# A change to a kernel

A Trainium2 kernel in raw Bass. Each change is traced through the code before it is run; then its result is given, and at the end why.

## The inputs

From the reference program:

~~~python
D_MODEL = 2048
BATCH = 1
SEQ = 256
DEPTH = 1
CHUNK = 64
HEAD_DIM = 128
SWA_Q_HEADS = 8
SWA_KV_HEADS = 2
WINDOW = 128
WINDOW_CHUNKS = WINDOW // CHUNK
SB_HEADS = 8
SB_BLOCK = 128
DN_HEADS = 8
DN_CONV = 4
SWA_Q_W = SWA_Q_HEADS * HEAD_DIM
SWA_KV_W = SWA_KV_HEADS * HEAD_DIM
SB_W = SB_HEADS * HEAD_DIM
DN_W = DN_HEADS * HEAD_DIM
IN_WIDTHS = (SWA_Q_W, SWA_KV_W, SWA_KV_W,
             SB_W, SB_W, SB_W,
             3 * DN_W, DN_HEADS, DN_HEADS, DN_W,
             D_MODEL, D_MODEL, D_MODEL)
N_IN = sum(IN_WIDTHS)
N_GROUPS = 4
EXPERTS_PER_GROUP = 8
N_EXPERTS = N_GROUPS * EXPERTS_PER_GROUP
TOP_K = 2
D_EXPERT = 512
MOE_BLOCK = 128
PLE_DIM = 256
kernel_name = "hybrid_swa_stickbreak_gdn_hiermoe"
~~~

The reference program's inputs, by name, type and shape:

~~~text
x: float32 [1, 256, 2048]
p: float32 [1, 1, 256, 256]
mix_norm: float32 [1, 2048]
w_in: float32 [1, 2048, 14864]
swa_q_norm: float32 [1, 128]
swa_k_norm: float32 [1, 128]
swa_sinks: float32 [1, 8]
sb_q_norm: float32 [1, 128]
sb_k_norm: float32 [1, 128]
dn_conv: float32 [1, 4, 3072]
dn_a_log: float32 [1, 8]
dn_dt_bias: float32 [1, 8]
dn_out_norm: float32 [1, 128]
w_branch_a: float32 [1, 1024, 2048]
w_branch_b: float32 [1, 1024, 2048]
w_branch_c: float32 [1, 1024, 2048]
w_out: float32 [1, 2048, 2048]
ffn_norm: float32 [1, 2048]
w_group: float32 [1, 2048, 4]
b_group: float32 [1, 4]
w_router: float32 [1, 2048, 32]
b_router: float32 [1, 32]
w_e_gate: float32 [1, 32, 2048, 512]
w_e_up: float32 [1, 32, 2048, 512]
w_e_down: float32 [1, 32, 512, 2048]
ple_norm: float32 [1, 2048]
w_ple_gate: float32 [1, 2048, 2048]
w_ple_proj: float32 [1, 256, 2048]
~~~

## The kernel

This version passes the check below. Parts that the changes do not touch are left out, as marked.

~~~python
import concourse.bass as bass
from concourse import mybir
from contextlib import ExitStack
F32 = mybir.dt.float32
F32R = mybir.dt.float32r
I32 = mybir.dt.int32
ALU = mybir.AluOpType
ACT = mybir.ActivationFunctionType
AX = mybir.AxisListType
ds = bass.ds
P = 128
D = 2048
KT = D // P
S = 256
TT = S // P
CH = 64
NCH = S // CH
NH = 8
SWQ, SWK, SWV = 0, 1024, 1280
SBQ, SBK, SBV = 1536, 2560, 3584
DNQ, DNK, DNV, DNAB, DNZ = 4608, 5632, 6656, 7680, 7696
GATE = 8720
N_IN = GATE + 3 * D
NE, NG, EPG = 32, 4, 8
DE = 512
WIN = 32
NSLOT = 2 * S
PLE = 256
HS = P ** -0.5
EPS = 1e-6
BIG = 1e30
F_NGC, F_BETA, F_BEG, F_KD, F_SINK, F_CONV = 0, 2, 4, 6, 8, 9
NF = 21
SMALL = 20
EXP_LN_SET = 6
PAIRS, PRO = 4, 4
NG_U, NU = 72, 88
def gate_units(i):
    return range(4) if i == 0 else range(6 * i - 2, 6 * i + 2)
def branch_units(i):
    return range(6 * i + 8, 6 * i + 10) if i < 11 else range(70, 72)
def out_units(n):
    return range(NG_U + 4 * n, NG_U + 4 * n + 4)
FIRST = 17
TRANSPOSE_AT = (26, 44, 62, 73)
PL_PIECE = (0, 1, 3, 4)
CHUNK_BANK = (0, 1, 2, 3, 4, 5, 0, 1)
ACC_BANK = (6, 4, 2, 0)
CHUNK_ORDER = (0, 1, 4, 5, 2, 3, 6, 7)
def hybrid_trunk(nc, x, p, mix_norm, w_in, swa_q_norm, swa_k_norm, swa_sinks, sb_q_norm, sb_k_norm, dn_conv,
                 dn_a_log, dn_dt_bias, dn_out_norm, w_branch_a, w_branch_b, w_branch_c, w_out, ffn_norm, w_group,
                 b_group, w_router, b_router, w_e_gate, w_e_up, w_e_down, ple_norm, w_ple_gate, w_ple_proj, out):
    ctx = ExitStack()
    with ctx:
        def sb(name, shape, dt=F32):
            return ctx.enter_context(nc.sbuf_tensor(name, shape, dt))
        sems = {}
        base = {name: (group, i) for group, names in (
            ("pool_step", ("ab_zero", "iota", "ident", "consts")),
            ("pe_step", ("ksw_ss", "rows_bc", "abT", "vT", "ab_tok", "gc", "lT_mm", "logits", "pT_mm", "counts", "places", "slots")),
            ("act_step", ("x_rms0", "x_rms", "ksw_sq", "ksw_rt", "v_raw", "abT_sb", "vt_sw", "ab_sp", "gc_exp", "x1_rms", "gexps")),
            ("dve_step", ("eps", "rb", "kT_sw", "ab_v", "g", "gc_sb", "maxes", "chosen", "pT", "windows",
                          "jobs"))) for i, name in enumerate(names)}
        base.update(x3T_in=("xnT_in", 8))
        for b in range(PAIRS):
            base[f"ufull{b}"] = (f"full{b}", 16 * (1 + 2 * NH))
        base["u_hi"], base["u_lo"] = ("w_hi", PRO + 8 * NH), ("v_lo", 4 * NH + 2)
        for b in PL_PIECE:
            base[f"plfull{b}"] = (f"mfull{b}", 16 * (NE // 2 if b < 2 else NE))
        def sem(name):
            name = base.get(name, (name, 0))[0]
            if name not in sems:
                sems[name] = ctx.enter_context(nc.semaphore(name))
            return sems[name]
        def event(name, n):
            name, before = base.get(name, (name, 0))
            return sem(name), n + before
# ... lines 78 to 92 left out
        def tmp(n):
            for a in arenas:
                if a[1] + n <= a[2]:
                    a[1] += n
                    return a[0][:, a[1] - n:a[1]]
            raise MemoryError(n)
# ... lines 99 to 104 left out
        pT = tmp(384)
# ... lines 106 to 112 left out
        abw, abT = r_dn.rearrange("p (t n) -> p t n", t=KT), r_sw
# ... lines 114 to 132 left out
        ident, ones, nones, negL, upper = (sb(n, [P, P]) for n in ("ident", "ones", "nones", "negL", "upper"))
# ... lines 134 to 137 left out
        iota = sb("iota", [P, NSLOT + WIN])
# ... lines 139 to 154 left out
        selw = tail[:, 1408:1472].rearrange("p (t s) -> p t s", t=TT)
# ... lines 156 to 161 left out
        h_tok = hp[:, :].rearrange("p (t k c) -> p t k c", t=TT, k=KT)
# ... lines 163 to 189 left out
        NPL = 8
# ... lines 191 to 194 left out
        bank = [ctx.enter_context(nc.psum_tensor(f"bank{i}", [P, 512], F32)) for i in range(8)]
        BLOCKS = (slice(0, CH), slice(CH, P))
# ... lines 197 to 211 left out
        def tile_cols(s, h):
            return (DNQ, DNK, DNV, SBV, SBQ, SBK, DNZ, SWQ)[s] + h * P
# ... lines 214 to 216 left out
        def _(sp):
# ... lines 218 to 220 left out
            for s, c in enumerate((SWK, SWK + P, SWV, SWV + P)):
                sp.dma_start(slot[s], w_in_v[:, :, c:c + P]).then_inc(sem(f"full{s}"), 16)
            sp.wait_ge(*event("ab_zero", 1))
            small = [(abw[:, :, 0:16], w_in_v[:, :, DNAB:DNAB + 16]),
# ... lines 225 to 240 left out
            for s in range(8):
                sp.wait_ge(*event("tile_mm", s + 1))
                sp.dma_start(slot[s % PAIRS], w_in_v[:, :, ds(tile_cols(s, 0), P)]).then_inc(sem(f"full{s % PAIRS}"), 16)
            with sp.Fori(1, NH) as h:
                for s in range(8):
                    sp.wait_ge(*event("tile_mm", 8 * h + s + 1))
                    sp.dma_start(slot[s % PAIRS], w_in_v[:, :, ds(tile_cols(s, 1) + (h - 1) * P, P)])\
                        .then_inc(sem(f"full{s % PAIRS}"), 16)
            def unit_load(u):
                if u < PAIRS:
# ... lines 251 to 265 left out
                sp.dma_start(unit_slot[u % PAIRS], of).then_inc(sem(f"ufull{u % PAIRS}"), 16)
            def expert_piece(i, e, odd=0):
                if isinstance(e, int) and e == 0 and i < 2:
                    return sp.dma_start(m_flat[i], weu_v[:, ds(e, 1), i * 4096:i * 4096 + 4096])
                if isinstance(e, int) and e == 0 and i < 4:
                    return sp.dma_start(m_flat[i], weg_v[:, ds(e, 1), (i - 2) * 4096:(i - 2) * 4096 + 4096])
                if i < 2:
                    return sp.dma_start(m_flat[i + 6 * odd], weg_v[:, ds(e, 1), i * 4096:i * 4096 + 4096])
                if i < 4:
                    return sp.dma_start(m_flat[i + 6 * odd if i == 2 else i], weu_v[:, ds(e, 1), (i - 2) * 4096:(i - 2) * 4096 + 4096])
                return sp.dma_start(m_down[i - 4], wed_v[:, ds(e, 1), 2 * (i - 4):2 * (i - 4) + 2, :])
# ... lines 277 to 299 left out
            def blocks_before(e):
                return sp.value_load(jobs[0:1, 1, ds(e, 1)], min_val=1, max_val=64)
            def later_pieces(h, odd, skip_up=False):
                e = 2 * h + odd
                first = isinstance(h, int) and h == 0
                if not first:
                    before = blocks_before(e - 1)
                    for i in range(3):
                        if skip_up and i == 2:
                            continue
                        sp.wait_ge(*event(f"mused{i}", before))
                        expert_piece(i, e, odd).then_inc(sem(f"mfull{i + 6 * odd}"), 16)
                before = blocks_before(e)
                if first:
# ... lines 314 to 340 left out
        def _(pool):
# ... lines 342 to 351 left out
            pool.drain()
            pool.tensor_copy(iota[:], ioi).then_inc(sem("iota"), 1)
            sel_(out=ident[:], in_=ident[:], compare_op=ALU.not_equal, fill=1.0, base=0, pattern=[[-1, P]],
                 channel_multiplier=1).then_inc(sem("ident"), 1)
# ... lines 356 to 375 left out
            def lo(p, t):
                pool.wait_ge(*event("w_hi", t + 1))
                pool.tensor_tensor(wl[p][:], slot[p], wh[p][:], ALU.subtract).then_inc(sem("w_lo"), 1)
# ... lines 379 to 383 left out
            def lo_pieces(p, t):
                pool.wait_ge(*event("w_hi", t + 1))
                for k in range(0, KT, 4):
                    i = pool.tensor_tensor(wl[p][:, k:k + 4, :], slot[p][:, k:k + 4, :], wh[p][:, k:k + 4, :], ALU.subtract)
                i.then_inc(sem("w_lo"), 1)
# ... lines 389 to 399 left out
        def _(pe):
            mm = pe.matmul
            pe.wait_ge(*event("ident", 1))
            def transposes(src, ready, evac, base):
                for i in range(8):
                    t, k = i // 4, 4 * (i % 4)
                    if i % 4 == 0:
                        pe.wait_ge(*event(ready, base // 4 + t + 1))
                    if i >= 4:
                        pe.wait_ge(*event(evac, base + i - 3))
                    for j in range(4):
                        m = pe.transpose(bank[2 + i % 4][:, j * P:j * P + P], src(t, k + j), ident[:])
                    m.then_inc(sem(evac + "_in"), 1)
# ... lines 413 to 434 left out
            mm(bank[2][:], ones[:], sq_sb, start=True, stop=True).then_inc(sem("ksw_ss"), 1)
# ... lines 436 to 438 left out
            mm(bank[6][:, 0:60], ones[0:1, :], rows[0:1, 0:60], start=True, stop=True).then_inc(sem("rows_bc"), 1)
# ... lines 440 to 444 left out
            m.then_inc(sem("abT"), 1)
            pe.wait_ge(*event("v_raw", 1))
            for i in range(2 * TT):
                m = pe.transpose(bank[3][:, i * P:i * P + P], sq_dn[:, i * P:i * P + P], ident[:])
            m.then_inc(sem("vT"), 1)
            PIECES = ((0, 6), (6, 12), (12, 20), (20, 32))
            def wide(h, q, hold=None):
                s = q // 4
                p, to = s % PAIRS, bank[s % 2]
# ... lines 454 to 470 left out
            def mix(m, n, dense):
                for q in range(4):
                    dense(q)
                pe.wait_ge(*event("sb_sq", n))
                mm(bank[5][:], ones[:], sq_sb, start=True, stop=True).then_inc(sem("sb_ss"), 1)
                for t in range(TT):
                    m_ = pe.transpose(bank[2][:, t * P:t * P + P], raw_v[:, t * P:t * P + P], ident[:])
# ... lines 478 to 480 left out
                pe.wait_ge(*event("sb_rt", n))
                mm(bank[5][:], ones[:], sq_dn, start=True, stop=True).then_inc(sem("dn_ss"), 1)
                dense(5)
                pe.wait_ge(*event("dn_rt", n))
                pe.wait_ge(*event("sw_sq", n))
                mm(bank[5][:, 0:S], ones[:], sq_sw, start=True, stop=True).then_inc(sem("sw_ss"), 1)
                dense(6)
                dense(7)
# ... lines 489 to 528 left out
                for r in range(6):
# ... lines 530 to 551 left out
                    if r == 1:
# ... lines 553 to 555 left out
                        mm(bank[2][:, S + P:2 * S], v_sb[:, 1, :], am[:, S:3 * P], start=False, stop=True,
                           skip_group_check=True).then_inc(sem("sb_av"), 1)
                dense(19, lambda: (pe.wait_ge(*event("dn_T", n)), pe.wait_ge(*event("dn_n21", n))))
                for t in range(TT):
# ... lines 560 to 581 left out
                mm(bank[6][:, P:S], inv[:, 1, :], vb[:, P:S], start=True, stop=False)
                mm(bank[6][:, P:S], nwT, state, start=False, stop=True).then_inc(sem("dn_v"), 1)
                mm(bank[4][:, P:S], state, eG, start=True, stop=False)
                dense(26)
                dense(27)
                pe.wait_ge(*event("dn_vn", 2 * n))
                mm(bank[4][:, P:S], vn[:, P:S], attnT[:, P:S], start=False, stop=True).then_inc(sem("dn_o"), 1)
                dense(28)
                dense(29)
                dense(30)
                dense(31)
                pe.wait_ge(*event("dn_osq", n))
                mm(bank[5][:, 0:S], ones[:], sq_dn[:, 0:S], start=True, stop=True).then_inc(sem("dn_oss"), 1)
            pe.wait_ge(*event("kT_sw", 1))
            wide(0, 0)
            pe.wait_ge(*event("abT_sb", 1))
            pe.wait_ge(*event("rb", 1))
            for t in range(TT):
                m = mm(bank[6][:, 64 + 16 * t:80 + 16 * t], abT[:, t * P:t * P + P], ab_sel[:], start=True, stop=True)
            m.then_inc(sem("ab_tok"), 1)
            for q in range(1, 5):
                wide(0, q)
            pe.wait_ge(*event("g", 1))
            mm(bank[7][:, 0:16], cumc, gt[:, 4, :], start=True, stop=True)
            mm(bank[7][:, 16:32], sufc, gt[:, 4, :], start=True, stop=True).then_inc(sem("gc"), 1)
            def row_products(of):
                for g in range(4):
                    m = mm(bank[3 + g][:], ones[32 * g:32 * g + 32, :], of[32 * g:32 * g + 32, 0:512], start=True, stop=True)
                m.then_inc(sem("row_mm"), 1)
# ... lines 611 to 624 left out
            with pe.Fori(1, NH) as h:
                mix(h - 1, h, lambda q, hold=None: wide(h, q, hold))
            def unit(u, to, hi, lo, k0, first, last, a=0, b=24, hold=None):
                p = u % PAIRS
                steps = [(x_, w_, t, k) for x_, w_ in ((hi, uh), (lo, uh), (hi, ul)) for t in range(TT) for k in range(4)]
# ... lines 630 to 643 left out
            tok = lambda t: slice(t * P, t * P + P)
            def gate_unit(i, j, a=0, b=24, hold=None):
                unit(gate_units(i)[j], bank[2 * (i % 2):2 * (i % 2) + 2], lambda k, t: xh[:, k, tok(t)],
                     lambda k, t: xl[:, k, tok(t)], 4 * j, j == 0, j == 3, a, b, hold)
            def first_gates(q, hold=None):
                if q == 0:
                    pe.wait_ge(*event("raw", 8 * NH))
                if q == FIRST:
                    pe.wait_ge(*event("sb_out", NH))
                i, q0, n = (0, 0, FIRST) if q < FIRST else (1, FIRST, 32 - FIRST)
                at, end = 96 * (q - q0) // n, 96 * (q - q0 + 1) // n
                while at < end:
                    b = min(end, at // 24 * 24 + 24)
                    gate_unit(i, at // 24, at % 24, b - at // 24 * 24, hold if b == end else None)
                    at = b
            mix(NH - 1, NH, first_gates)
            def gate(i):
                if i >= 2:
                    pe.wait_ge(*event("gsig", 2 * i - 2))
                for j in range(4):
                    gate_unit(i, j)
            def branch(i):
                b = i % 3
                if i == 11:
                    pe.wait_ge(*event("mT_lo", 6))
                elif i >= 1:
                    pe.wait_ge(*event("prod", 2 * i))
                if i < 3:
                    pe.wait_ge(*event("o_hi", b + 1))
                    pe.wait_ge(*event("o_lo", b + 1))
                for j in range(2):
                    unit(branch_units(i)[j], bank[6:8] if i in (0, 11) else bank[4:6], lambda k, t: oh[:, b, k, tok(t)],
                         lambda k, t: ol[:, b, k, tok(t)], 4 * j, j == 0, j == 1)
            def merged_transposes(n):
                for t in range(TT):
                    pe.wait_ge(*event("merging", 6 * n + 5 + t))
                    if n:
                        pe.wait_ge(*event("mT_lo", 2 * n - 1 + t))
                    for j in range(4):
                        m = pe.transpose(bank[6 + t][:, j * P:j * P + P], macc[t][:, j * P:j * P + P], ident[:])
                    m.then_inc(sem("mT_in"), 1)
# ... lines 685 to 690 left out
            def x1_transposes(n):
                for t in range(TT):
                    pe.wait_ge(*event("x1", 2 * n + t + 1))
                    if n:
                        pe.wait_ge(*event("x1T", 2 * n - 1 + t))
                    for j in range(4):
                        m = pe.transpose(bank[4 + t][:, j * P:j * P + P], x_tok[:, t, (4 * n + j) * P:(4 * n + j) * P + P], ident[:])
                    m.then_inc(sem("x1T_in"), 1)
            def part_logits(n):
                pe.wait_ge(*event("x1T", 2 * n + 2))
                for k in range(4):
                    m = mm(bank[6][0:NG + NE, 0:S], wr[:, 4 * n + k, :], x1T[n % 2][:, k, :], start=(n + k == 0),
                           stop=(n == 2 and k == 3))
                if n == 2:
                    m.then_inc(sem("lT_mm"), 1)
                else:
                    m.then_inc(sem("lT_part"), 1)
# ... lines 708 to 724 left out
            for t in range(TT):
                pe.wait_ge(*event("x1T", 7 + t))
                logits = bank[7][:, t * 36:t * 36 + 36]
                mm(logits, lT[:, t * P:t * P + P], ident[0:NG + NE, 0:NG + NE], start=True, stop=False)
                for k in range(4):
                    m = mm(logits, x1T[1][:, k, t * P:t * P + P], wr[:, 12 + k, :], start=False, stop=(k == 3))
            m.then_inc(sem("logits"), 1)
            pe.wait_ge(*event("p_in", 32))
            for j in range(2):
                for t in range(TT):
                    m = pe.transpose(bank[0][:, (2 * j + t) * P:(2 * j + t) * P + P], pin[:, t, j * P:j * P + P], ident[:])
            m.then_inc(sem("pT_mm"), 1)
            pe.wait_ge(*event("chosen", 1))
            O = rt[:, 6]
            mm(bank[6][0:NE, 128:256], O[:, 0, :], ones[:], start=True, stop=False)
            mm(bank[6][0:NE, 128:256], O[:, 1, :], ones[:], start=False, stop=True).then_inc(sem("counts"), 1)
            mm(bank[7][:, 0:32], upper[:], O[:, 0, :], start=True, stop=False, skip_group_check=True)
            mm(bank[7][:, 32:64], upper[:], O[:, 1, :], start=False, stop=False, skip_group_check=True)
            mm(bank[7][:, 32:64], ones[:], O[:, 0, :], start=False, stop=False, skip_group_check=True)
            pe.wait_ge(*event("windows", 1))
            for t in range(TT):
                m = mm(bank[7][:, t * 32:t * 32 + 32], cntb, upper[0:NE, 0:NE], start=False, stop=(t == 1),
                       skip_group_check=True)
            m.then_inc(sem("places"), 1)
            mm(bank[2][:, 0:32], cntb, upper[0:NE, 0:NE], start=True, stop=True)
            mm(bank[2][:, 32:64], nwb, upper[0:NE, 0:NE], start=True, stop=True)
            mm(bank[2][:, 64:96], nwb, ident[0:NE, 0:NE], start=True, stop=True).then_inc(sem("slots"), 1)
            def combine(v, t):
                if t == 0:
                    pe.wait_ge(*event("y", v))
                pe.wait_ge(*event("x2", 2 * v - 1 + t))
                for j in range(4):
                    m = mm(bank[4 + j][:], swT[32 * j:32 * j + 32, t, :], ysb[32 * j:32 * j + 32, :], start=True, stop=True)
                return m
            def window(v, gate_full, full, odd, first=False):
                at = (2, 3, 0, 1) if first else (0, 1, 2, 3)
                pe.wait_ge(*event("selw", v))
                pe.wait_ge(*event("hidden", v))
                for t in range(TT):
                    for j in range(4):
                        m = mm(bank[0][32 * j:32 * j + 32, :], selw[:, t, :], h_rows[:, t, 512 * j:512 * j + 512],
                               start=(t == 0), stop=(t == 1))
                m.then_inc(sem("xg_mm"), 1)
                combine(v, 0).then_inc(sem("c_mm"), 1)
                pe.wait_ge(*event("xg", v))
                for q in range(4):
                    m = pe.transpose(bank[1][:, q * P:q * P + P], xg[:, q * P:q * P + P], ident[:])
                m.then_inc(sem("xw_mm"), 1)
                pe.wait_ge(*event("xw", v))
                for i, b in ((0, 0), (1, 0), (2, 1), (3, 1)):
                    piece, n = (at[i] + 6 * odd, gate_full) if i < 3 else (at[i], full)
                    pe.wait_ge(*event(f"mfull{piece}", n))
                    for k in range(8):
                        for j in range(4):
                            m = mm(bank[b][32 * j:32 * j + 32, 0:P], xw[:, 8 * (i % 2) + k, :],
                                   m_gu[piece][:, k, j * P:j * P + P], start=(i % 2 == 0 and k == 0),
                                   stop=(i % 2 == 1 and k == 7))
                            if i == 2 and k == 0 and j == 0:
                                m.then_inc(sem(f"mused{at[1]}"), 1)
                    if i == 1:
                        m.then_inc(sem("gate_mm"), 1)
                        combine(v, 1).then_inc(sem("c_mm"), 1)
                    elif i == 3:
                        m.then_inc(sem("up_mm"), 1)
                    else:
                        m.then_inc(sem(f"mused{at[i]}"), 1)
                pe.wait_ge(*event("sw", v))
                for t in range(TT):
                    m = pe.transpose(bank[2][:, t * P:t * P + P], sw[:, t, :], ident[:])
                    if t == 0:
                        m.then_inc(sem(f"mused{at[3]}"), 1)
                m.then_inc(sem("swT_mm"), 1)
                pe.wait_ge(*event("swT", v))
                pe.wait_ge(*event("hidden", v + 1))
                pe.transpose(bank[2][:, S:S + P], hh, ident[:]).then_inc(sem("hT_mm"), 1)
                pe.wait_ge(*event("hidT", v))
                for i in range(2):
                    pe.wait_ge(*event(f"mfull{4 + i}", full))
                    for a in range(2):
                        for j in range(4):
                            c = 2 * i + a
                            m = mm(bank[3][32 * j:32 * j + 32, :], hT[:, 32 * c:32 * c + 32],
                                   m_down[i][:, 0, a, j * 512:j * 512 + 512], start=(c == 0), stop=(c == 3))
                    if i == 1:
                        m.then_inc(sem("y_mm"), 1)
                    else:
                        m.then_inc(sem("mused4"), 1)
            def expert(h, odd):
                e = 2 * h + odd
                gate_full, full = (h + 1) * 16, (e + 1) * 16
                first = isinstance(h, int) and e == 0
                w0 = 0 if first else pe.value_load(jobs[0:1, 1, ds(e, 1)], min_val=0, max_val=64)
                more = pe.value_load(jobs[0:1, 0, ds(e, 1)], min_val=0, max_val=7)
                with pe.Fori(0, more + 1) as w:
                    window(w0 + w + 1, gate_full, full, odd, first)
            def ple_part(n):
                for t in range(TT):
                    for j in range(2):
                        m = mm(bank[t][:], kT_sw[:, j, t * P:t * P + P], wpp[:, j, ds(n * 512, 512)],
                               start=(j == 0), stop=(j == 1))
                m.then_inc(sem("pple_mm"), 1)
            pe.wait_ge(*event("jobs", 1))
            pe.wait_ge(*event("h_tok", 2))
            pe.wait_ge(*event("wpp_in", 16))
            expert(0, 0)
            expert(0, 1)
            expert(1, 0)
            expert(1, 1)
            with pe.Fori(2, 6) as h:
                for odd in range(2):
                    expert(h, odd)
                ple_part(h - 2)
            with pe.Fori(6, NE // 2) as h:
                for odd in range(2):
                    expert(h, odd)
            more = pe.value_load(jobs[0:1, 0, NE - 1:NE], min_val=0, max_val=7)
            w0 = pe.value_load(jobs[0:1, 1, NE - 1:NE], min_val=0, max_val=64)
            def last_rows(i):
                t, j = i // 4, i % 4
                if i >= 6:
                    pe.wait_ge(*event("x3_lo", i - 5))
                mm(bank[CHUNK_BANK[i]][:], swT[32 * j:32 * j + 32, t, :], ysb[32 * j:32 * j + 32, :], start=True, stop=True)\
                    .then_inc(sem("last_mm"), 1)
            def chunk_T(i):
                t, j = i // 4, i % 4
                pe.wait_ge(*event("x2_last", i + 1))
                for k in range(4):
                    m = pe.transpose(bank[CHUNK_BANK[i]][:, k * P:k * P + P],
                                     x_tok[:, t, (4 * j + k) * P:(4 * j + k) * P + P], ident[:])
                m.then_inc(sem("x3T_in"), 1)
            def ple_mm(u, t, product, ks=range(8), first=False, last=False):
                x_, w_ = ((x3h, plh[u % 2]), (x3l, plh[u % 2]), (x3h, pll[u % 4]))[product]
                for k in ks:
                    m = mm(bank[ACC_BANK[u // 2] + t][:], x_[:, 8 * (u % 2) + k, t * P:t * P + P], w_[:, k, :],
                           start=(first and k == 0), stop=(last and k == 7))
                return m
            pe.wait_ge(*event("y", w0 + more + 2))
            pe.wait_ge(*event("x2", 2 * (w0 + more) + 3))
            for i in range(6):
                last_rows(i)
# ... lines 865 to 902 left out
        def bc(ap, shape):
            return ap.to_broadcast(shape)
        @block.scalar
        def _(act):
            def f(out, in_, func, **kw):
                return act.activation(out, in_, func, **kw)
            def load_exp_ln():
                act.add_instruction(mybir.InstLoadActFuncSet(act_func_set_id=EXP_LN_SET, name=nc.get_next_instruction_name(),
                                                             engine=mybir.EngineType.Activation))
            def inverse_root(to, of, scale):
                f(to, of, ACT.Ln, scale=scale, bias=epsb[:, 0:1])
                act.drain()
                return f(to, to, ACT.Exp, scale=-0.5)
# ... lines 916 to 922 left out
            def hi(h, s):
                p, before = s % PAIRS, 0 if isinstance(h, int) and h < 0 else 1 + 2 * h + s // PAIRS
                act.wait_ge(*event(f"full{p}", 16 * (before + 1)))
                f(wh[p][:], slot[p], ACT.Copy).then_inc(sem("w_hi"), 1)
            def x_hi(t):
                for k in range(0, KT, 4):
                    act.wait_ge(*event("xnT", 4 * t + k // 4 + 1))
                    f(xh[:, k:k + 4, t * P:t * P + P], xnT[:, k:k + 4, t * P:t * P + P], ACT.Copy).then_inc(sem("x_hi"), 1)
# ... lines 931 to 937 left out
            f(sq_sb, bank[0][:], ACT.Square).then_inc(sem("ksw_sq"), 1)
            act.wait_ge(*event("ksw_ss", 1))
            inverse_root(r_sb, bank[2][:], 1.0 / P).then_inc(sem("ksw_rt"), 1)
            act.wait_ge(*event("tile_mm", 4))
            f(sq_dn, bank[1][:], ACT.Copy).then_inc(sem("v_raw"), 1)
            hi(0, 0)
            act.wait_ge(*event("abT", 1))
            f(abT, bank[7][:, 0:S], ACT.Copy).then_inc(sem("abT_sb"), 1)
            act.wait_ge(*event("vT", 1))
            f(vt_sw, bank[3][:].rearrange("p (g n) -> p g n", g=2), ACT.Copy).then_inc(sem("vt_sw"), 1)
            hi(0, 1)
# ... lines 949 to 960 left out
            def decay_rows(g):
                act.wait_ge(*event("row_mm", 1))
                t, hq = g // 2, g % 2
                f(Gb[:, 4 * hq:4 * hq + 4, t * P:t * P + P], bank[3 + g][:].rearrange("p (h n) -> p h n", h=4), ACT.Copy)\
                    .then_inc(sem("Gb"), 1)
            def mix(n, evac, hi, sigmoid_conv):
# ... lines 967 to 1015 left out
                act.wait_ge(*event("sw_prT", n))
                f(pT, bank[4][:, 0:384], ACT.Copy).then_inc(sem("sw_pT"), 1)
                hi(5)
                for r in range(5):
# ... lines 1020 to 1052 left out
            def conv_sig(n):
                act.wait_ge(*event("dn_conv", n))
                f(ex, cv, ACT.Sigmoid).then_inc(sem("dn_sig"), 1)
# ... lines 1056 to 1064 left out
            def unit_hi(u):
                act.wait_ge(*event(f"ufull{u % PAIRS}", 16 * (u // PAIRS + 1)))
                f(uh[u % PAIRS], unit_slot[u % PAIRS], ACT.Copy).then_inc(sem("u_hi"), 1)
            def sig(i):
                act.wait_ge(*event("unit_mm", gate_units(i)[3] + 1))
                if i:
                    act.wait_ge(*event("merging", 2 * i))
                for t in range(TT):
                    f(esig[t], bank[2 * (i % 2) + t][:], ACT.Sigmoid).then_inc(sem("gsig"), 1)
            def merged_hi(n):
                for t in range(TT):
                    act.wait_ge(*event("mT_in", 2 * n + t + 1))
                    f(mh[:, 4 * n:4 * n + 4, t * P:t * P + P], bank[6 + t][:].rearrange("p (k n) -> p k n", k=4), ACT.Copy)\
                        .then_inc(sem("mT_hi"), 1)
            def x1_squares(n):
                for t in range(TT):
                    act.wait_ge(*event("x1", 2 * n + t + 1))
                    f(ysb, x_tok[:, t, n * 512:n * 512 + 512], ACT.Square,
                      accum_out=sm[:, 4 * t + n:4 * t + n + 1])
                    act.drain()
            def o_hi(b):
                f(oh[:, b, :, :], outs[:, b, :, :], ACT.Copy).then_inc(sem("o_hi"), 1)
# ... lines 1087 to 1100 left out
            x1_squares(2)
            act.wait_ge(*event("lT_mm", 1))
            f(lT, bank[6][0:NG + NE, 0:S], ACT.Copy).then_inc(sem("lT"), 1)
            x1_squares(3)
# ... lines 1105 to 1109 left out
            for t in range(TT):
                f(h_tok[:, t, :, :], x_tok[:, t, :].rearrange("p (c k) -> p k c", k=KT), ACT.Copy,
                  scale=rs2[:, 4 + t:5 + t]).then_inc(sem("h_tok"), 1)
            act.wait_ge(*event("maxes", 1))
            f(rsm[:, 8, :], rsm[:, 7, :], ACT.Exp)
            for t in range(TT):
                f(lg[:, t, 0:NG], lg[:, t, 0:NG], ACT.Exp, bias=rsm[:, 6, t:t + 1], accum_out=rsm[:, 9, t:t + 1])
            act.drain().then_inc(sem("gexps"), 1)
            def window(v):
                act.wait_ge(*event("gate_mm", v))
                f(eg, bank[0][:, 0:P], ACT.Sigmoid).then_inc(sem("gate_sig"), 1)
                act.wait_ge(*event("swT_mm", v))
                f(swT, bank[2][:, 0:S].rearrange("p (t n) -> p t n", t=TT), ACT.Copy).then_inc(sem("swT"), 1)
                act.wait_ge(*event("hT_mm", v))
                f(hT, bank[2][:, S:S + P], ACT.Copy).then_inc(sem("hidT"), 1)
                act.wait_ge(*event("y_mm", v))
                f(ysb, bank[3][:], ACT.Copy).then_inc(sem("y"), 1)
# ... lines 1127 to 1132 left out
            def chunk_hi(i):
                t, j = i // 4, i % 4
                act.wait_ge(*event("x3T_in", i + 1))
                f(x3h[:, 4 * j:4 * j + 4, t * P:t * P + P], bank[CHUNK_BANK[i]][:].rearrange("p (k n) -> p k n", k=4), ACT.Copy)\
                    .then_inc(sem("x3_hi"), 1)
            def ple_hi(q):
                u, half = q // 2, q % 2
                if half == 0:
                    act.wait_ge(*event(f"plfull{PL_PIECE[u % 4]}", 16 * (u // 4 + 1)))
                    if u >= 2:
                        act.wait_ge(*event("plh_used", u - 1))
                        act.wait_ge(*event("p_lo", u - 1))
                for k in range(4 * half, 4 * half + 4):
                    i = f(plh[u % 2][:, k, :], pl_slot[u % 4][:, k, :], ACT.Copy,
                          scale=ngp[:, 8 * (u % 2) + k:8 * (u % 2) + k + 1])
                i.then_inc(sem("p_hi"), 1)
# ... lines 1149 to 1177 left out
        def _(dve):
            tt, ts, stt = dve.tensor_tensor, dve.tensor_scalar, dve.scalar_tensor_tensor
            def nxt():
                dve.drain()
# ... lines 1182 to 1189 left out
            def x_norm(t):
                dve.wait_ge(*event("x_rms" if t else "x_rms0", 1))
                ts(x_n[:, t, :], x_tok[:, t, :], rs2[:, 4 + t:5 + t], None, ALU.mult).then_inc(sem("x_n"), 1)
# ... lines 1193 to 1204 left out
            def lo(p, t):
                dve.wait_ge(*event("w_hi", t + 1))
                tt(wl[p][:], slot[p], wh[p][:], ALU.subtract).then_inc(sem("v_lo"), 1)
# ... lines 1208 to 1226 left out
            g_ = lambda i: tth(gt[:, i, :])
            tt(g_(0), ab_psum[:, :, 0:8], bc(rb[:, 0:8].unsqueeze(1), [P, TT, 8]), ALU.add).then_inc(sem("ab_v"), 1)
            dve.wait_ge(*event("ab_sp", 1))
            stt(g_(2), g_(0), 0.0, g_(1), ALU.max, ALU.add)
            ts(gt[:, 5, :], gt[:, 5, :], 1.0, None, ALU.add)
            nxt()
            stt(g_(4), g_(2), -1.0, bc(gt[:, 3, 0:8].unsqueeze(1), [P, TT, 8]), ALU.mult, ALU.mult).then_inc(sem("g"), 1)
            dve.reciprocal(head[:, F_BETA:F_BETA + 2, :], g_(5))
            dve.wait_ge(*event("gc", 1))
            dve.tensor_copy(gt[:, 6:8, :].rearrange("p i n -> p (i n)"), bank[7][:, 0:32]).then_inc(sem("gc_sb"), 1)
            nxt()
# ... lines 1238 to 1245 left out
            def add_halves(s, h):
                to = (raw_dn[:, 0, 3:], raw_dn[:, 1, 3:], raw_dn[:, 2, 3:], raw_v, raw_sb[:, 0, :], raw_sb[:, 1, :],
                      raw_z, raw_sw)[s]
                dve.wait_ge(*event("tile_mm", 8 * h + s + PRO + 1))
                dve.tensor_reduce(to, bank[s % 2][:].rearrange("p (a n) -> p n a", a=2), AX.X, ALU.add).then_inc(sem("raw"), 1)
            def row_diag(i):
                tt((cv, ex)[i][:, 0:512].rearrange("p (h n) -> p h n", h=4),
                   bc(bank[2][:, i * P:i * P + P].unsqueeze(1), [P, 4, P]), bc(ab_sel[:, 0:4].unsqueeze(2), [P, 4, P]),
                   ALU.mult).then_inc(sem("row_diag"), 1)
            def neg_beta(g):
                t, hq = g // 2, g % 2
                tt(nBb[:, 4 * hq:4 * hq + 4, t * P:t * P + P], bank[3 + g][:].rearrange("p (h n) -> p h n", h=4),
                   bc(nmask.unsqueeze(1), [P, 4, P]), ALU.mult)
# ... lines 1259 to 1286 left out
            def silu(n):
                dve.wait_ge(*event("dn_sig", n))
                tt(cv, cv, ex, ALU.mult).then_inc(sem("dn_silu"), 1)
            def mix(n, next_tap, next_silu, lo, evac):
# ... lines 1291 to 1302 left out
                G = Gb[:, one, :].rearrange("p a s -> p (a s)")
# ... lines 1304 to 1309 left out
                dve.wait_ge(*event("sw_rt", n))
                stt(q_sw, raw_sw, gains[:, 6:7], r_sw, ALU.mult, ALU.mult).then_inc(sem("sw_q"), 1)
                dve.wait_ge(*event("sb_ln", n))
                stt(sp, bank[3][:, 0:384], 0.0, za, ALU.max, ALU.add)
                nxt()
                spd = sp.rearrange("p (b n) -> p b n", b=3)[:, 0:3:2, :]
                tt(spd, spd, bc(upper[:].unsqueeze(1), [P, 2, P]), ALU.mult).then_inc(sem("sb_sp"), 1)
                lo(3)
                evac(1)
# ... lines 1319 to 1323 left out
                nxt()
                ts(sm[:, 2:4], sm[:, 0:2], hs[:, F_SINK:F_SINK + 1], -1.0, ALU.max, ALU.mult).then_inc(sem("sw_max"), 1)
                dve.wait_ge(*event("dn_dec", n))
                dve.wait_ge(*event("dn_kk", n))
# ... lines 1328 to 1345 left out
                ts(smx[:, 0:P], smx[:, 0:P], sm[:, 10:11], None, ALU.mult)
                ts(smx[:, P:3 * P], smx[:, P:3 * P], sm[:, 11:12], None, ALU.mult).then_inc(sem("sw_pr"), 1)
                evac(2)
                lo(4)
# ... lines 1350 to 1403 left out
            def unit_lo(u):
                dve.wait_ge(*event("u_hi", u + 1))
                tt(ul[u % PAIRS], unit_slot[u % PAIRS], uh[u % PAIRS], ALU.subtract).then_inc(sem("u_lo"), 1)
            def o_lo(b):
                dve.wait_ge(*event("o_hi", b + 1))
                tt(ol[:, b, :, :], outs[:, b, :, :], oh[:, b, :, :], ALU.subtract).then_inc(sem("o_lo"), 1)
# ... lines 1410 to 1424 left out
            def merged_lo(n):
                for t in range(TT):
                    dve.wait_ge(*event("mT_hi", 2 * n + t + 1))
                    tt(ml[:, 4 * n:4 * n + 4, t * P:t * P + P], bank[6 + t][:].rearrange("p (k n) -> p k n", k=4),
                       mh[:, 4 * n:4 * n + 4, t * P:t * P + P], ALU.subtract).then_inc(sem("mT_lo"), 1)
            def x1_add(n):
                dve.wait_ge(*event("unit_mm", out_units(n)[3] + 1))
                dve.wait_ge(*event("x_in", 16))
                for t in range(TT):
                    o = x_tok[:, t, n * 512:n * 512 + 512]
                    tt(o, o, bank[2 * (n % 2) + t][:], ALU.add).then_inc(sem("x1"), 1)
            def x1_evac(n):
                for t in range(TT):
                    dve.wait_ge(*event("x1T_in", 2 * n + t + 1))
                    if n == 2:
                        dve.wait_ge(*event("lT_part", 1))
                    if n == 3:
                        dve.wait_ge(*event("lT_part", 2))
                    tt(x1T[n % 2][:, :, t * P:t * P + P], bank[4 + t][:].rearrange("p (k n) -> p k n", k=4),
                       bc(ngr[:, 4 * n:4 * n + 4].unsqueeze(2), [P, 4, P]), ALU.mult).then_inc(sem("x1T"), 1)
            unit_lo(10)
            o_lo(2)
# ... lines 1447 to 1460 left out
            x1_evac(3)
            dve.wait_ge(*event("logits", 1))
            R = lambda i: rsm[:, i, :]
            b8 = lambda i, w: bc(rsm[:, i, :].unsqueeze(2), [P, TT, w])
# ... lines 1465 to 1491 left out
            nxt()
            def first_max(m, first, one_hot, scratch):
                dve.tensor_reduce(R(m), el, AX.X, ALU.max)
                nxt()
                tt(scratch, el, b8(m, NE), ALU.is_equal)
                nxt()
                tt(scratch, scratch, bc(desc[:, NG:].unsqueeze(1), [P, TT, NE]), ALU.mult)
                nxt()
                dve.tensor_reduce(R(first), scratch, AX.X, ALU.max)
                nxt()
                tt(one_hot, bc(desc[:, NG:].unsqueeze(1), [P, TT, NE]), b8(first, NE), ALU.is_equal)
                nxt()
# ... lines 1504 to 1506 left out
            nxt()
            first_max(4, 5, oh2, rt[:, 5])
            tt(R(7), R(4), R(2), ALU.subtract).then_inc(sem("maxes"), 1)
            O = rt[:, 6]
            tt(O, oh1, oh2, ALU.add).then_inc(sem("chosen"), 1)
            dve.wait_ge(*event("pT_mm", 1))
            dve.tensor_copy(kT_sw[:].rearrange("p j s -> p (j s)"), bank[0][:]).then_inc(sem("pT"), 1)
            dve.wait_ge(*event("counts", 1))
            dve.tensor_copy(cntb, bank[6][0:NE, 128:256])
            nxt()
            tt(cmp8[:], bc(cntb[:, 0:1], [NE, 8]), thr[:], ALU.is_gt)
            nxt()
            dve.tensor_reduce(thr[:, 0:1], cmp8[:], AX.X, ALU.add)
            nxt()
            ts(nwb, bc(thr[:, 0:1], [NE, P]), 1.0, None, ALU.add).then_inc(sem("windows"), 1)
            dve.wait_ge(*event("gexps", 1))
            ts(R(10), R(8), 1.0, None, ALU.add)
            nxt()
            tt(R(10), R(10), R(9), ALU.mult)
            nxt()
            dve.reciprocal(R(11), R(10))
            nxt()
            tt(R(12), R(11), R(8), ALU.mult)
            nxt()
            tt(rt[:, 7], oh1, b8(11, NE), ALU.mult)
            tt(rt[:, 8], oh2, b8(12, NE), ALU.mult)
            nxt()
            tt(posw[:, 2:4, :], rt[:, 7], rt[:, 8], ALU.add)
            dve.wait_ge(*event("places", 1))
            pos = bank[7][:, 0:64].rearrange("p (t e) -> p t e", t=TT)
            stt(rt[:, 9], pos, 1.0, O, ALU.add, ALU.mult)
            nxt()
            ts(posw[:, 0:2, :], rt[:, 9], 1.0, None, ALU.subtract).then_inc(sem("hidden"), 1)
            dve.wait_ge(*event("slots", 1))
            dve.tensor_copy(jobs[0:1, 2, :], bank[2][0:1, 0:32])
            dve.tensor_copy(jobs[0:1, 1, :], bank[2][0:1, 32:64])
            ts(jobs[0:1, 0, :], bank[2][0:1, 64:96], 1.0, None, ALU.subtract).then_inc(sem("jobs"), 1)
            dve.engine_nop().then_inc(sem("x2"), 1)
            nxt()
            def projected(n):
                dve.wait_ge(*event("pple_mm", n + 1))
                for t in range(TT):
                    dve.tensor_copy(pple[:, t, ds(n * 512, 512)], bank[t][:])
            def add(v, t):
                dve.wait_ge(*event("c_mm", 2 * v - 1 + t))
                for j in range(4):
                    o = x_tok[:, t, j * 512:j * 512 + 512]
                    i = tt(o, o, bank[4 + j][:], ALU.add)
                i.then_inc(sem("x2"), 1)
            def window(v, c):
                for t in range(TT):
                    i = ts(selw[:, t, :], iota[:, ds(c, WIN)], pw[:, t:t + 1], None, ALU.is_equal)
                i.then_inc(sem("selw"), 1)
                dve.wait_ge(*event("xg_mm", v))
                dve.tensor_copy(xg, bank[0][:]).then_inc(sem("xg"), 1)
                dve.wait_ge(*event("xw_mm", v))
                tt(xw.rearrange("p (j q) s -> p q j s", j=4), bank[1][:].rearrange("p (q j s) -> p q j s", q=4, j=4),
                   bc(ngf[:].rearrange("p (j q) -> p q j", j=4).unsqueeze(3), [P, 4, 4, WIN]), ALU.mult)\
                    .then_inc(sem("xw"), 1)
                add(v, 0)
                dve.wait_ge(*event("gate_sig", v))
                tt(eg, eg, bank[0][:, 0:P], ALU.mult)
                for t in range(TT):
                    i = ts(sw[:, t, :].rearrange("p (j s) -> p j s", j=4), bc(iota[:, ds(c, WIN)].unsqueeze(1), [P, 4, WIN]),
                           pw[:, t:t + 1], pw[:, 2 + t:3 + t], ALU.is_equal, ALU.mult)
                i.then_inc(sem("sw"), 1)
                nxt()
                dve.wait_ge(*event("up_mm", v))
                tt(hh, eg, bank[1][:, 0:P], ALU.mult).then_inc(sem("hidden"), 1)
                add(v, 1)
            def expert(e):
                if not isinstance(e, int):
                    w0 = dve.value_load(jobs[0:1, 1, ds(e, 1)], min_val=0, max_val=64)
                    c0 = dve.value_load(jobs[0:1, 2, ds(e, 1)], min_val=0, max_val=NSLOT)
                else:
                    w0 = c0 = 0
                more = dve.value_load(jobs[0:1, 0, ds(e, 1)], min_val=0, max_val=7)
                dve.tensor_copy(pw[:], posw[:, :, ds(e, 1)].rearrange("p a e -> p (a e)"))
                nxt()
                with dve.Fori(0, more + 1) as w:
                    c = nc.s_assert_within(c0 + w * WIN, 0, NSLOT, skip_runtime_bounds_check_because=
                                           "a window starts before its expert's last slot")
                    window(w0 + w + 1, c)
            expert(0)
            with dve.Fori(1, 4) as e:
                expert(e)
            with dve.Fori(2, 6) as h:
                expert(2 * h)
                expert(2 * h + 1)
                projected(h - 2)
            with dve.Fori(12, NE) as e:
                expert(e)
            def chunk_add(i):
                t, j = i // 4, i % 4
                o = x_tok[:, t, j * 512:j * 512 + 512]
                dve.wait_ge(*event("last_mm", i + 1))
                tt(o, o, bank[CHUNK_BANK[i]][:], ALU.add).then_inc(sem("x2_last"), 1)
            def chunk_lo(i):
                t, j = i // 4, i % 4
                hi = x3h[:, 4 * j:4 * j + 4, t * P:t * P + P]
                dve.wait_ge(*event("x3_hi", CHUNK_ORDER.index(i) + 1))
                tt(x3l[:, 4 * j:4 * j + 4, t * P:t * P + P], bank[CHUNK_BANK[i]][:].rearrange("p (k n) -> p k n", k=4), hi,
                   ALU.subtract).then_inc(sem("x3_lo"), 1)
            def ple_lo(u):
                for k in range(8):
                    if k % 4 == 0:
                        dve.wait_ge(*event("p_hi", 2 * u + k // 4 + 1))
                    i = stt(pll[u % 4][:, k, :], pl_slot[u % 4][:, k, :], ngp[:, 8 * (u % 2) + k:8 * (u % 2) + k + 1],
                            plh[u % 2][:, k, :], ALU.mult, ALU.subtract)
                i.then_inc(sem("p_lo"), 1)
# ... lines 1617 to 1624 left out
            def result(n):
                for t in range(TT):
                    c = slice(n * 512, n * 512 + 512)
                    dve.wait_ge(*event("ple_sig", 2 * n + t + 1))
                    tt(pe_e[t], pe_e[t], pple[:, t, c], ALU.mult)
                    nxt()
                    tt(x_tok[:, t, c], x_tok[:, t, c], pe_e[t], ALU.add).then_inc(sem("result"), 1)
# ... lines 1632 to 1638 left out
_INS = ["x", "p", "mix_norm", "w_in", "swa_q_norm", "swa_k_norm", "swa_sinks", "sb_q_norm", "sb_k_norm", "dn_conv",
# ... lines 1640 to 1642 left out
def kernel(**inputs):
# ... lines 1644 to 1648 left out
    for name in _INS:
        a = _np.ascontiguousarray(inputs[name])
        arrays[f"in_{name}"] = a
        args.append(nc.dram_tensor(f"in_{name}", a.shape, mybir.dt.from_np(a.dtype), kind="ExternalInput").ap())
    args.append(nc.dram_tensor("out_0", (1, S, D), F32, kind="ExternalOutput").ap())
# ... lines 1654 to 1657 left out
~~~

## The check

Each version is built for the chip and then run in the instruction-level simulator with its race detector on. The run must end, and the outputs must be finite and agree with the reference within bounds. A version can fail by a data race, a semaphore race, a deadlock, NaN or inf, wrong values, a read of memory that it has not written, or a refusal by the build. The simulator fills memory that was never written with NaN and refuses most reads of bytes that still belong to an earlier tile.

## Change 1, to the kernel above

~~~diff
--- before.py
+++ after.py
@@ -57,7 +57,7 @@
         sems = {}
         base = {name: (group, i) for group, names in (
             ("pool_step", ("ab_zero", "iota", "ident", "consts")),
-            ("pe_step", ("ksw_ss", "rows_bc", "abT", "vT", "ab_tok", "gc", "lT_mm", "logits", "pT_mm", "counts", "places", "slots")),
+            ("pe_step", ("ksw_ss", "rows_bc", "abT", "vT", "ab_tok", "gc", "lT_mm", "logits", "pT_mm", "counts", "ranks", "places", "slots")),
             ("act_step", ("x_rms0", "x_rms", "ksw_sq", "ksw_rt", "v_raw", "abT_sb", "vt_sw", "ab_sp", "gc_exp", "x1_rms", "gexps")),
             ("dve_step", ("eps", "rb", "kT_sw", "ab_v", "g", "gc_sb", "maxes", "chosen", "pT", "windows",
                           "jobs"))) for i, name in enumerate(names)}
@@ -740,7 +740,7 @@
             mm(bank[6][0:NE, 128:256], O[:, 1, :], ones[:], start=False, stop=True).then_inc(sem("counts"), 1)
             mm(bank[7][:, 0:32], upper[:], O[:, 0, :], start=True, stop=False, skip_group_check=True)
             mm(bank[7][:, 32:64], upper[:], O[:, 1, :], start=False, stop=False, skip_group_check=True)
-            mm(bank[7][:, 32:64], ones[:], O[:, 0, :], start=False, stop=False, skip_group_check=True)
+            mm(bank[7][:, 32:64], ones[:], O[:, 0, :], start=False, stop=False, skip_group_check=True).then_inc(sem("ranks"), 1)
             pe.wait_ge(*event("windows", 1))
             for t in range(TT):
                 m = mm(bank[7][:, t * 32:t * 32 + 32], cntb, upper[0:NE, 0:NE], start=False, stop=(t == 1),
@@ -756,15 +756,18 @@
                 for j in range(4):
                     m = mm(bank[4 + j][:], swT[32 * j:32 * j + 32, t, :], ysb[32 * j:32 * j + 32, :], start=True, stop=True)
                 return m
-            def window(v, gate_full, full, odd, first=False):
-                at = (2, 3, 0, 1) if first else (0, 1, 2, 3)
-                pe.wait_ge(*event("selw", v))
-                pe.wait_ge(*event("hidden", v))
+            def gather(n):
+                pe.wait_ge(*event("selw", n))
                 for t in range(TT):
                     for j in range(4):
                         m = mm(bank[0][32 * j:32 * j + 32, :], selw[:, t, :], h_rows[:, t, 512 * j:512 * j + 512],
                                start=(t == 0), stop=(t == 1))
                 m.then_inc(sem("xg_mm"), 1)
+            def window(v, gate_full, full, odd, first=False):
+                at = (2, 3, 0, 1) if first else (0, 1, 2, 3)
+                if not first:
+                    pe.wait_ge(*event("hidden", v))
+                    gather(v + 1)
                 combine(v, 0).then_inc(sem("c_mm"), 1)
                 pe.wait_ge(*event("xg", v))
                 for q in range(4):
@@ -809,6 +812,8 @@
                         m.then_inc(sem("y_mm"), 1)
                     else:
                         m.then_inc(sem("mused4"), 1)
+                if first:
+                    gather(v + 1)
             def expert(h, odd):
                 e = 2 * h + odd
                 gate_full, full = (h + 1) * 16, (e + 1) * 16
@@ -823,8 +828,10 @@
                         m = mm(bank[t][:], kT_sw[:, j, t * P:t * P + P], wpp[:, j, ds(n * 512, 512)],
                                start=(j == 0), stop=(j == 1))
                 m.then_inc(sem("pple_mm"), 1)
+            pe.wait_ge(*event("h_tok", 2))
+            pe.wait_ge(*event("pT", 1))
+            gather(1)
             pe.wait_ge(*event("jobs", 1))
-            pe.wait_ge(*event("h_tok", 2))
             pe.wait_ge(*event("wpp_in", 16))
             expert(0, 0)
             expert(0, 1)
@@ -1519,6 +1526,13 @@
             dve.tensor_reduce(thr[:, 0:1], cmp8[:], AX.X, ALU.add)
             nxt()
             ts(nwb, bc(thr[:, 0:1], [NE, P]), 1.0, None, ALU.add).then_inc(sem("windows"), 1)
+            dve.wait_ge(*event("ranks", 1))
+            place0 = R(13)
+            stt(place0.unsqueeze(2), bank[7][:, 0:64].rearrange("p (t e) -> p t e", t=TT)[:, :, 0:1], 1.0, O[:, :, 0:1], ALU.add, ALU.mult)
+            nxt()
+            for t in range(TT):
+                i = ts(selw[:, t, :], iota[:, 1:1 + WIN], place0[:, t:t + 1], None, ALU.is_equal)
+            i.then_inc(sem("selw"), 1)
             dve.wait_ge(*event("gexps", 1))
             ts(R(10), R(8), 1.0, None, ALU.add)
             nxt()
@@ -1553,11 +1567,14 @@
                     o = x_tok[:, t, j * 512:j * 512 + 512]
                     i = tt(o, o, bank[4 + j][:], ALU.add)
                 i.then_inc(sem("x2"), 1)
-            def window(v, c):
+            def select(c):
                 for t in range(TT):
                     i = ts(selw[:, t, :], iota[:, ds(c, WIN)], pw[:, t:t + 1], None, ALU.is_equal)
                 i.then_inc(sem("selw"), 1)
-                dve.wait_ge(*event("xg_mm", v))
+            def window(v, c, first=False):
+                if not first:
+                    select(c)
+                dve.wait_ge(*event("xg_mm", v if first else v + 1))
                 dve.tensor_copy(xg, bank[0][:]).then_inc(sem("xg"), 1)
                 dve.wait_ge(*event("xw_mm", v))
                 tt(xw.rearrange("p (j q) s -> p q j s", j=4), bank[1][:].rearrange("p (q j s) -> p q j s", q=4, j=4),
@@ -1574,8 +1591,11 @@
                 dve.wait_ge(*event("up_mm", v))
                 tt(hh, eg, bank[1][:, 0:P], ALU.mult).then_inc(sem("hidden"), 1)
                 add(v, 1)
+                if first:
+                    select(c + WIN)
             def expert(e):
-                if not isinstance(e, int):
+                first = isinstance(e, int)
+                if not first:
                     w0 = dve.value_load(jobs[0:1, 1, ds(e, 1)], min_val=0, max_val=64)
                     c0 = dve.value_load(jobs[0:1, 2, ds(e, 1)], min_val=0, max_val=NSLOT)
                 else:
@@ -1584,9 +1604,11 @@
                 dve.tensor_copy(pw[:], posw[:, :, ds(e, 1)].rearrange("p a e -> p (a e)"))
                 nxt()
                 with dve.Fori(0, more + 1) as w:
-                    c = nc.s_assert_within(c0 + w * WIN, 0, NSLOT, skip_runtime_bounds_check_because=
+                    c = nc.s_assert_within(c0 + w * WIN, 0, NSLOT - WIN if first else NSLOT, skip_runtime_bounds_check_because=
                                            "a window starts before its expert's last slot")
-                    window(w0 + w + 1, c)
+                    window(w0 + w + 1, c, first)
+                if first:
+                    dve.wait_ge(*event("xg_mm", more + 2))
             expert(0)
             with dve.Fori(1, 4) as e:
                 expert(e)
~~~

### Trace

1. Hunks in order.
   - The `pe_step` name list gains `"ranks"` between `counts` and `places`, so the offsets of `places` and `slots` move up by one.
   - The third rank matmul into `bank[7][:, 32:64]` gets `.then_inc(sem("ranks"), 1)`.
   - PE: `gather(n)` is split from `window`. It touches `selw`, `h_rows`, bank 0 and `xg_mm`. Non-first windows call `gather(v + 1)` at the top; first windows call it at the end.
   - PE: `gather(1)` is issued after waits on `h_tok` and `pT`, ahead of the waits on `jobs` and `wpp_in`.
   - DVE: after `windows`, a wait on `ranks`, a read of `bank[7]` into `place0 = R(13)`, and two `is_equal` writes of `selw` with one `selw` increment.
   - DVE: `select(c)` is split from `window`; `xg_mm` counts become `v` or `v + 1`; a closing wait on `xg_mm` at `more + 2`; the bound on `c` changes for expert 0.

2. Does the new name shift any count wrongly? `pe_step` is ksw_ss 0, rows_bc 1, abT 2, vT 3, ab_tok 4, gc 5, lT_mm 6, logits 7, pT_mm 8, counts 9, ranks 10, places 11, slots 12. PE increments in that program order: `counts` by the second `bank[6]` matmul, `ranks` by the matmul on `ones`, then `places`, then `slots`. `event("ranks", 1)` is therefore 11 and `event("places", 1)` is 12. PE matmuls complete in program order, so each value names one increment. The numbering holds.

3. Can DVE's wait on `ranks` deadlock? PE's rank matmuls come after its wait on `chosen`, which DVE increments before `pT`. PE's next wait is on `windows`, which DVE increments before `dve.wait_ge(*event("ranks", 1))`. Neither waits on something behind the other, so both proceed.

4. Who else uses bank 7 while DVE takes its new read? DVE order:
   - `ts(nwb, ...).then_inc(sem("windows"), 1)`
   - `dve.wait_ge(*event("ranks", 1))`
   - `stt(place0.unsqueeze(2), bank[7][:, 0:64]...[:, :, 0:1], ...)`, which reads columns 0 and 32 on all 128 partitions.

   PE order after the increment of `ranks`:
   - `pe.wait_ge(*event("windows", 1))`
   - for t = 0: `mm(bank[7][:, 0:32], cntb, upper..., start=False)`
   - for t = 1: `mm(bank[7][:, 32:64], cntb, ...)`, with `places` on the last.

   The wait on `ranks` puts the read after the rank matmuls. What holds the two matmuls of `places` back until the read is done? Their only new gate is `windows`, and DVE increments that on the `ts` that precedes the read. Once `windows` and `ranks` have both fired, PE may write columns 0 and 32 while the DVE `stt` reads them. DVE's first signal after the read is `selw`, and PE waits for that only in `gather(1)`, which is issued after `places` and `slots`. Nothing orders the pair in either direction.

5. Is the overlap harmless because expert 0's offset is zero? With the exclusive prefix that `upper` evidently gives, the value added to columns 0 and 32 is 0, so a read on either side would return the same rank. But the bytes are written by an accumulating matmul all the same, and the Trainium skill's PSUM page says that a TensorE write and a VectorE read of one bank and quadrant at once is a `PSUM_COLLISION` error, whether or not the columns coincide. Here the columns coincide as well. In the earlier code the only DVE read of these ranks, `pos = bank[7][:, 0:64]`, followed `dve.wait_ge(*event("places", 1))`, behind the last write. The new read has no such cover.

6. Could the read still be ordered by a later dependency through `cntb` or `nwb`? PE reads `cntb`, and DVE finished writing it before `windows`. There is no later write for PE to wait on. The gap stays.

7. Are the new operands legal? `place0.unsqueeze(2)` is [128, 2, 1], matched by the bank 7 slice and `O[:, :, 0:1]`; one input is in PSUM and one in SBUF, which VectorE may take. The definition of `rsm` is left out, so the existence of row 13 is not visible. `place0` is (rank + 1) times 0 or 1, so it is compared with `iota[:, 1:33]`: rank r matches column r, and an unchosen token's 0 matches nothing. `nxt()` stands between the write of `place0` and its use as a scalar.

8. `selw` lies in `tail`, whose other users are partly left out. Its first write here moves earlier on DVE; the printed lines show no other reader at that point.

9. Does `gather(1)` overwrite bank 0 too early? `pT_mm` wrote bank 0 and DVE copied it to `kT_sw` with the increment of `pT`; `pe.wait_ge(*event("pT", 1))` closes that. `event("selw", 1)` and `h_tok` at 2 cover both operands.

10. Gather counts, with `more` = 1 for expert 0.
    - `gather(1)` comes before the loop.
    - Window 1 ends with `gather(2)`, window 2 with `gather(3)`; DVE selects the first ahead, then after windows 1 and 2. Both sides count 3.
    - DVE waits on `xg_mm` at 1, 2, then `more + 2` = 3.
    - Expert 1 has v = 3: DVE selects (fourth `selw`), PE calls `gather(4)`, DVE waits on `xg_mm` at 4 = `v + 1`.
    - The last expert with v = N has `gather(N + 1)`, matched likewise.

    The counts agree on every trip.

11. Reuse within the first loop. `select(c + WIN)` overwrites `selw` after `xg_mm` at v, so the old gather is done. `gather(v + 1)` at the window's end follows PE's wait on `hidden` at v + 1, which DVE increments after multiplying `eg` by bank 0 and after ACT's `gate_sig`. Bank 0 is free. Expert 1's `select` follows the wait at `more + 2`. `iota[:, ds(c + WIN, WIN)]` ends at most at 512 + 32 = 544, the width of `iota`.

12. Forecast. The look-ahead counting is sound, and the values would probably be right. The fault is the DVE `stt` on bank 7 columns 0 and 32 against PE's two `places` matmuls: the same bytes, two engines, released by `windows` before the read, with no wait between them on any schedule. A race detector that follows semaphores should report this pair. The unseen size of `rsm` and the layout of `tail` are lesser doubts.

Verdict before the run: it fails with a data race (chance of passing: 4 in 100).

### Result

The version failed with a data race.

~~~text
PsumBankConflict: PSUM bank conflict (core 0): DVE READ(bank7) and the earlier PE WRITE(bank7) both use PSUM bank 7, partitions 0-31, and nothing orders them: the earlier instruction is PE instruction #5237 and engine DVE is only synchronized with PE instructions through #5235.
Prior Instruction I-4410 :  PE Matmult out=[dt.float32@bank7_set+32:[[512, 128], [1, 32]]] in=[dt.float32@upper_set:[[128, 32], [1, 32]], dt.float32@raw_sb_set:[[512, 32], [1, 128]]] start_tensor_calc=False stop_tensor_calc=True tile_size=(32, 128) tile_position=(0, 0)  update:S[pe_step]++1
Current Instruction I-8391 : DVE TensorScalarPtr wait:S[pe_step]>=11 out=[dt.float32@rsm_set+26:[[32, 128], [1, 2]]] in=[dt.float32@bank7_set:[[512, 128], [32, 2]], 1, dt.float32@raw_dn_set+384:[[777, 128], [32, 2]]] op0=AluOpType.add reverse0=False op1=AluOpType.mult reverse1=False apply_transpose=False is_tensor_scalar_addr=False is_scalar_tensor_tensor=True is_tensor_tensor_scan=False negate_second_output=False 
~~~

## Trying a fix

Step 4 found it: DVE's `stt` (I-8391) waits `pe_step>=11`, which is `ranks`, covering PE through #5235, while I-4410 (#5237) is the t = 1 `places` matmul, on `bank7_set+32`. The read must follow both writes; step 5's zero offset keeps its values, so waiting for `places` supplies the order.

~~~diff
--- before.py
+++ after.py
@@ -1527,5 +1527,5 @@
             nxt()
             ts(nwb, bc(thr[:, 0:1], [NE, P]), 1.0, None, ALU.add).then_inc(sem("windows"), 1)
-            dve.wait_ge(*event("ranks", 1))
+            dve.wait_ge(*event("places", 1))
             place0 = R(13)
             stt(place0.unsqueeze(2), bank[7][:, 0:64].rearrange("p (t e) -> p t e", t=TT)[:, :, 0:1], 1.0, O[:, :, 0:1], ALU.add, ALU.mult)
~~~

`places` is count 12 of `pe_step`, carried by the last matmul into bank 7, so the read follows both writes. PE needs only `windows` to get there, which DVE has already raised: no deadlock. Expert 0's prefix adds 0, so `place0` is unchanged, and `gather(1)` still precedes the wait on `jobs`. `ranks` keeps its place in the numbering. The message shows `rsm` 32 wide, so row 13 fits; the earlier write of `selw` inside `tail` remains the main risk. Chance of passing: 86 in 100.

The patched version passed the check.

The run confirms the order that `places` gives, in the simulator only; the patched version was not run on a chip. The patch cures the fault, but gives up computing `place0` beside the `places` matmuls, and nothing waits for `ranks` any more. "The read must follow both writes" is too strong: finishing it before `windows` is raised would also order them. "The last matmul into bank 7" holds only of that group; `combine` writes it later.

## Why change 1 failed

The deciding rule is on the Trainium skill's PSUM page: two engines on one bank and quadrant at once collide. Before the change, DVE first read these ranks as `pos`, behind the group's last matmul. On a chip the faulty version could go wrong: if the accesses overlap, the page says the hardware reports the collision and readers mostly get wrong data. That overlap was not run on a chip.

The trace in hindsight. Step 4 decided it, with step 5 supplying the collision rule. Recounted: `ranks` at offset 10 gives 11 and `places` gives 12; with `more` = 1 both sides reach three gathers and DVE waits at 1, 2 and 3; the `iota` end is 480 + 32 + 32 = 544.

Step 5's zero prefix at column 0 and step 7's rank comparison rest on the left-out contents of `upper` and `iota`, and step 8 on the layout of `tail`. The message's `rsm` row width of 32 already shows that row 13 fits. The pass of the patched version, which keeps that row and the early `selw` write, settles step 12's doubt about `tail` for the simulator only.

To carry over. When a read of an accumulating PSUM bank is moved ahead of the group's final signal, check that the later matmuls into the same bank and quadrants wait for the read. A semaphore on the matmul just before them covers only what came earlier.
